# Ordering of the lane generators that build the seven-product x forms and load constants, with a gate in front of the two-column block jobs

A Trainium2 kernel in Tile, reviewed for correctness before it was run.

## The reference

~~~python
import jax, jax.numpy as jnp
from jax import lax
import numpy as np
D_MODEL = 4096
BATCH = 1
SEQ = 256
DEPTH = 1
CHUNK = 64
GMLP_BLOCK = 128
GMLP_WIDTH = D_MODEL // 2
GMLP_GROUP_DIM = 128
GMLP_GROUPS = GMLP_WIDTH // GMLP_GROUP_DIM
DN_WIDTH = D_MODEL // 2
DN_HEAD_DIM = 128
DN_HEADS = DN_WIDTH // DN_HEAD_DIM
CONV_WIDTH = 4
NORM_EPS = 1e-6
IN_SIZES = (GMLP_WIDTH, GMLP_WIDTH, GMLP_WIDTH, 3 * DN_WIDTH, DN_WIDTH, DN_HEADS, DN_HEADS, D_MODEL, D_MODEL)
N_IN_COLS = 3 * GMLP_WIDTH + 4 * DN_WIDTH + 2 * DN_HEADS + 2 * D_MODEL
kernel_name = "hybrid_gmlp_gated_deltanet_trunk"
def rms_norm(x, g):
    xf = x.astype(jnp.float32)
    y = xf * lax.rsqrt(jnp.mean(xf * xf, axis=-1, keepdims=True) + NORM_EPS)
    return (y * g.astype(jnp.float32)).astype(x.dtype)
def layer_norm(x, g, b):
    xf = x.astype(jnp.float32)
    mu = jnp.mean(xf, axis=-1, keepdims=True)
    xc = xf - mu
    y = xc * lax.rsqrt(jnp.mean(xc * xc, axis=-1, keepdims=True) + NORM_EPS)
    return (y * g.astype(jnp.float32) + b.astype(jnp.float32)).astype(x.dtype)
def l2_normalize(x):
    return x * lax.rsqrt(jnp.sum(x * x, axis=-1, keepdims=True) + NORM_EPS)
def split_columns(proj):
    parts, start = [], 0
    for size in IN_SIZES:
        parts.append(proj[..., start:start + size])
        start += size
    return parts
def causal_depthwise_conv(x, w):
    c = x.shape[-1]
    return lax.conv_general_dilated(
        x, w[:, None, :], window_strides=(1,), padding=[(CONV_WIDTH - 1, 0)],
        dimension_numbers=("NWC", "WIO", "NWC"), feature_group_count=c)
def gmlp_spatial_gating(u, v, ln_g, ln_b, w_s, b_s):
    bsz, seq, _ = u.shape
    nb = seq // GMLP_BLOCK
    v = layer_norm(v, ln_g, ln_b)
    chunk_id = jnp.arange(GMLP_BLOCK) // CHUNK
    mask = chunk_id[None, :] <= chunk_id[:, None]
    ws = jnp.where(mask[None], w_s, jnp.zeros((), w_s.dtype))
    vb = v.reshape(bsz, nb, GMLP_BLOCK, GMLP_GROUPS, GMLP_GROUP_DIM)
    mixed = jnp.einsum("gpq,bnqgc->bnpgc", ws, vb) + b_s.T[None, None, :, :, None]
    return u * mixed.reshape(bsz, seq, GMLP_WIDTH)
def to_chunks(t):
    bsz, seq = t.shape[0], t.shape[1]
    t = t.reshape(bsz, seq // CHUNK, CHUNK, *t.shape[2:])
    return jnp.moveaxis(t, 2, 3)
def gated_delta_rule(q, k, v, beta, g):
    bsz, seq, nh, dk = q.shape
    dv = v.shape[-1]
    qc, kc, vc = to_chunks(q), to_chunks(k), to_chunks(v)
    bc, gcum = to_chunks(beta), jnp.cumsum(to_chunks(g), axis=-1)
    idx = jnp.arange(CHUNK)
    incl = idx[:, None] >= idx[None, :]
    strict = idx[:, None] > idx[None, :]
    decay = jnp.exp(jnp.where(incl, gcum[..., :, None] - gcum[..., None, :], -jnp.inf))
    kk = jnp.einsum("bnhid,bnhjd->bnhij", kc, kc)
    lmat = jnp.where(strict, bc[..., :, None] * kk * decay, 0.0)
    gam = jnp.exp(gcum)
    rhs = jnp.concatenate([bc[..., None] * vc, (bc * gam)[..., None] * kc], axis=-1)
    sol = lax.linalg.triangular_solve(jnp.eye(CHUNK, dtype=jnp.float32) + lmat, rhs,
                                      left_side=True, lower=True, unit_diagonal=True)
    u_new, k_cum = sol[..., :dv], sol[..., dv:]
    aqk = jnp.einsum("bnhid,bnhjd->bnhij", qc, kc) * decay
    q_dec = qc * gam[..., None]
    k_dec = kc * jnp.exp(gcum[..., -1:] - gcum)[..., None]
    g_end = gam[..., -1]
    def step(state, inp):
        u_i, kcum_i, aqk_i, qd_i, kd_i, ge_i = inp
        w = u_i - jnp.einsum("bhcd,bhde->bhce", kcum_i, state)
        o = jnp.einsum("bhcd,bhde->bhce", qd_i, state) + jnp.einsum("bhij,bhje->bhie", aqk_i, w)
        state = ge_i[..., None, None] * state + jnp.einsum("bhcd,bhce->bhde", kd_i, w)
        return state, o
    xs = tuple(jnp.moveaxis(t, 1, 0) for t in (u_new, k_cum, aqk, q_dec, k_dec, g_end))
    state0 = jnp.zeros((bsz, nh, dk, dv), jnp.float32)
    _, o = lax.scan(step, state0, xs)
    o = jnp.swapaxes(jnp.moveaxis(o, 0, 1), 2, 3)
    return o.reshape(bsz, seq, nh, dv)
def setup_inputs(seed: int = 0) -> dict:
    key = jax.random.key(seed)
    ks = jax.random.split(key, 20)
    f32 = jnp.float32
    nrm = lambda k, shape, scale: jax.random.normal(k, shape, f32) * scale
    x = nrm(ks[0], (BATCH, SEQ, D_MODEL), 1.0)
    norm_g = 1.0 + nrm(ks[1], (DEPTH, D_MODEL), 0.02)
    w_in = nrm(ks[2], (DEPTH, D_MODEL, N_IN_COLS), D_MODEL ** -0.5)
    conv_w = nrm(ks[3], (DEPTH, CONV_WIDTH, 3 * DN_WIDTH), CONV_WIDTH ** -0.5)
    a_log = jnp.log(jax.random.uniform(ks[4], (DEPTH, DN_HEADS), f32, 1.0, 16.0))
    dt = jnp.exp(jax.random.uniform(ks[5], (DEPTH, DN_HEADS), f32, np.log(1e-3), np.log(1e-1)))
    dt_bias = dt + jnp.log(-jnp.expm1(-dt))
    dn_norm_g = 1.0 + nrm(ks[6], (DEPTH, DN_HEAD_DIM), 0.02)
    ln_g = 1.0 + nrm(ks[7], (DEPTH, GMLP_WIDTH), 0.02)
    ln_b = nrm(ks[8], (DEPTH, GMLP_WIDTH), 0.02)
    w_s = nrm(ks[9], (DEPTH, GMLP_GROUPS, GMLP_BLOCK, GMLP_BLOCK), GMLP_BLOCK ** -0.5)
    b_s = 1.0 + nrm(ks[10], (DEPTH, GMLP_GROUPS, GMLP_BLOCK), 0.1)
    w_br_gmlp = nrm(ks[11], (DEPTH, GMLP_WIDTH, D_MODEL), GMLP_WIDTH ** -0.5)
    w_br_dn = nrm(ks[12], (DEPTH, DN_WIDTH, D_MODEL), DN_WIDTH ** -0.5)
    w_out = nrm(ks[13], (DEPTH, D_MODEL, D_MODEL), D_MODEL ** -0.5)
    final_g = 1.0 + nrm(ks[14], (D_MODEL,), 0.02)
    return {"x": x, "norm_g": norm_g, "w_in": w_in, "conv_w": conv_w, "a_log": a_log,
            "dt_bias": dt_bias, "dn_norm_g": dn_norm_g, "ln_g": ln_g, "ln_b": ln_b,
            "w_s": w_s, "b_s": b_s, "w_br_gmlp": w_br_gmlp, "w_br_dn": w_br_dn,
            "w_out": w_out, "final_g": final_g}
def reference(x, norm_g, w_in, conv_w, a_log, dt_bias, dn_norm_g, ln_g, ln_b, w_s, b_s,
              w_br_gmlp, w_br_dn, w_out, final_g):
    bsz, seq, _ = x.shape
    for l in range(DEPTH):
        h = rms_norm(x, norm_g[l])
        proj = h @ w_in[l]
        u_pre, v_pre, z_gm, qkv_pre, z_dn, b_pre, a_pre, gate_gm, gate_dn = split_columns(proj)
        y_gm = gmlp_spatial_gating(jax.nn.gelu(u_pre, approximate=False),
                                   jax.nn.gelu(v_pre, approximate=False),
                                   ln_g[l], ln_b[l], w_s[l], b_s[l])
        y_gm = (y_gm * jax.nn.silu(z_gm)) @ w_br_gmlp[l]
        qkv = jax.nn.silu(causal_depthwise_conv(qkv_pre, conv_w[l]))
        hs = (bsz, seq, DN_HEADS, DN_HEAD_DIM)
        q = l2_normalize(qkv[..., :DN_WIDTH].reshape(hs).astype(jnp.float32)) * (DN_HEAD_DIM ** -0.5)
        k = l2_normalize(qkv[..., DN_WIDTH:2 * DN_WIDTH].reshape(hs).astype(jnp.float32))
        v = qkv[..., 2 * DN_WIDTH:].reshape(hs).astype(jnp.float32)
        beta = jax.nn.sigmoid(b_pre.astype(jnp.float32))
        g = -jnp.exp(a_log[l].astype(jnp.float32)) * jax.nn.softplus(
            a_pre.astype(jnp.float32) + dt_bias[l].astype(jnp.float32))
        o = gated_delta_rule(q, k, v, beta, g)
        o = rms_norm(o, dn_norm_g[l]).astype(x.dtype).reshape(bsz, seq, DN_WIDTH)
        y_dn = (o * jax.nn.silu(z_dn)) @ w_br_dn[l]
        merged = jax.nn.sigmoid(gate_gm) * y_gm + jax.nn.sigmoid(gate_dn) * y_dn
        x = x + merged @ w_out[l]
    return rms_norm(x, final_g)
_first_inputs = setup_inputs
def setup_inputs(seed=0):
    import zlib
    import numpy as np
    out = dict(_first_inputs(seed))
    spreads = {}
    factors = {'norm_g': 4.131,
     'dn_norm_g': 8.0,
     'ln_g': 8.0,
     'ln_b': 8.0,
     'b_s': 2.962,
     'final_g': 2.784}
    for name, (base, spread) in spreads.items():
        noise = np.random.default_rng([zlib.crc32(name.encode()), seed]).standard_normal(out[name].shape)
        drawn = base * np.exp(spread * noise) if base else spread * noise
        out[name] = __import__('jax').numpy.asarray(drawn.astype(out[name].dtype))
    for name, factor in factors.items():
        out[name] = (out[name] * factor).astype(out[name].dtype)
    return out
_narrow_inputs = setup_inputs
def setup_inputs(seed=0):
    out = dict(_narrow_inputs(seed))
    wider = {'dn_norm_g': 8.32, 'ln_g': 3.78, 'ln_b': 3.86, 'final_g': 3.13}
    for name, times in wider.items():
        mean = out[name].mean()
        out[name] = (mean + times * (out[name] - mean)).astype(out[name].dtype)
    return out
_drawn_inputs = setup_inputs
def setup_inputs(seed=0):
    import zlib
    import numpy as np
    out = dict(_drawn_inputs(seed))
    spreads = {}
    factors = {}
    for name, (base, spread) in spreads.items():
        noise = np.random.default_rng([zlib.crc32(name.encode()), seed]).standard_normal(out[name].shape)
        drawn = base * np.exp(spread * noise) if base else spread * noise
        out[name] = __import__('jax').numpy.asarray(drawn.astype(out[name].dtype))
    for name, factor in factors.items():
        out[name] = (out[name] * factor).astype(out[name].dtype)
    return out
~~~

## The kernel before

This version read memory that it had not written, or went out of bounds:

~~~text
RuntimeError: Attempt to read data for sbuf tensor gf0_154 (id: 34) accessed memory that's uninitialized
~~~

Parts that the change does not touch are left out, as marked.

~~~python
from contextlib import ExitStack
import numpy as np
import concourse.bass as bass
import concourse.tile as tile
from concourse import mybir
from concourse._compat import with_exitstack
F32 = mybir.dt.float32
F32R = mybir.dt.float32r
AF = mybir.ActivationFunctionType
ALU = mybir.AluOpType
AX = mybir.AxisListType
PSUM = bass.MemoryType.PSUM
DRAM = bass.MemoryType.DRAM
P = 128
S = 256
D = 4096
KT = D // P
W = D // 2
NC = 512
EPS = 1e-6
U0, V0, ZG0, Q0, K0, VV0, ZD0, BA0, GG0, GD0 = (
    0, 2048, 4096, 6144, 8192, 10240, 12288, 14336, 14368, 18464)
KPD = 2
LEAD = 3
BLK = 64
SUB = 32
TAIL = 5
WARM = 9
SEVEN = (0, 2, 4, 6, 7, 9, 11, 12, 14)
class Job:
    def __init__(self, w, col, nk, src, done, before=None):
        self.w, self.col, self.nk, self.src = w, col, nk, src
        self.done, self.before = done, before
class Block:
    def __init__(self, w, col, nk, src, forms, done, before=None):
        self.w, self.col, self.nk, self.src, self.forms = w, col, nk, src, forms
# ... lines 37 to 42 left out
def trunk(ctx, tc, t):
    nc = tc.nc
    V, A, T, G = nc.vector, nc.scalar, nc.tensor, nc.gpsimd
    cst = ctx.enter_context(tc.tile_pool(name="cst", bufs=1))
    xtp = ctx.enter_context(tc.tile_pool(name="xtp", bufs=1))
    wp = ctx.enter_context(tc.tile_pool(name="wp", bufs=4))
    dr = ctx.enter_context(tc.tile_pool(name="dr", bufs=1, space=DRAM))
    pm = ctx.enter_context(tc.tile_pool(name="pm", bufs=6, space=PSUM))
    ps = ctx.enter_context(tc.tile_pool(name="ps", bufs=2, space=PSUM))
    def bank():
        return ps.tile([P, 512], F32, name="side")
    ng = cst.tile([P, KT], F32, name="ng")
    warm = cst.tile([P, 1], F32, name="warm")
    V.memset(warm, 0.0)
    A.copy(warm, warm)
    wz = wp.tile([P, KPD, NC], F32R, name="wl")[:, 0]
# ... lines 59 to 62 left out
    xs = [xtp.tile([P, 2, 4, S], F32R, name=f"xs{k}") for k in range(KT // 4)]
    ident = cst.tile([P, P], F32, name="ident")
    upr = cst.tile([P, P], F32, name="upr")
    low = cst.tile([P, P], F32, name="low")
    lowr = cst.tile([P, P], F32R, name="lowr")
    ones = cst.tile([P, P], F32, name="ones")
    half = cst.tile([P, 8], F32, name="half")
    rstd = cst.tile([P, 2], F32, name="rstd")
    dng = cst.tile([P, P], F32, name="dng")
    alog = cst.tile([P, 16], F32, name="alog")
    dtb = cst.tile([P, 16], F32, name="dtb")
    beta = cst.tile([P, 2, 16], F32, name="beta")
    gl = cst.tile([P, 2, 16], F32, name="gl")
    glh = cst.tile([P, 2, 16], F32R, name="glh")
    gll = cst.tile([P, 2, 16], F32R, name="gll")
    gam = cst.tile([P, 16], F32, name="gam")
    kdec = cst.tile([P, 16], F32, name="kdec")
    ygs = [dr.tile([P, 4, S], F32, name=f"ygs{c}") for c in range(4)]
    yds = [dr.tile([P, 4, S], F32, name=f"yds{c}") for c in range(4)]
    pres = {(q, g): dr.tile([S + 3, NC], F32, name=f"pre{q}{g}") for q in "kqv" for g in range(4)}
    sgs = [dr.tile([P, 2, NC], F32, name=f"sgs{c}") for c in range(16)]
# ... lines 84 to 88 left out
    def rs(out, in_, n):
        G.tensor_tensor(out=out, in0=in_, in1=half[:, 0:n], op=ALU.pow)
    lanes = [[], []]
    wait = [0, 0]
    def step():
        for i, q in enumerate(lanes):
            if wait[i] > 0:
                wait[i] -= 1
                continue
            while q:
                try:
                    n = next(q[0])
# ... lines 101 to 104 left out
    def drain(only=None):
        while any(q for i, q in enumerate(lanes) if only is None or i in only):
            step()
    def done_by():
        drain()
# ... lines 110 to 125 left out
    def fetch(job, k, apart=False):
        raw = wp.tile([P, KPD, NC], F32, name="raw", bufs=5)
# ... lines 128 to 134 left out
    def split0(raw):
        h = wp.tile([P, KPD, NC], F32R, name="wh")
        l = wp.tile([P, KPD, NC], F32R, name="wl")
# ... lines 138 to 143 left out
    def split(raw, end=False):
        pool, tag = (pd, "e") if end else (wp, "")
        h = pool.tile([P, KPD, NC], F32R, name="wh" + tag, bufs=TAIL if end else 4)
        l = pool.tile([P, KPD, NC], F32R, name="wl" + tag, bufs=TAIL if end else 4)
# ... lines 148 to 160 left out
    def block_acc():
        acc = {n: pm.tile([P, 512], F32, name="acc") for n in ("P1", "P6", "P7", "P5", "P4", "P2")}
# ... lines 163 to 167 left out
    def quad_mms(p, h, l, acc):
# ... lines 169 to 182 left out
        for name, (xh, xl), i in work:
            job.left[name] -= 1
            f, e = name not in job.begun, job.left[name] == 0
            job.begun.add(name)
            T.matmul(acc[name], lhsT=xh, rhs=h[:, i], start=f, stop=False)
# ... lines 188 to 207 left out
    def quad_split(p, raw):
        r0, r1 = raw
        if p.kind == "a":
            t12 = px.tile([P, 2, NC], F32, name="tt", bufs=3)
            t34 = px.tile([P, 2, NC], F32, name="tt", bufs=3)
            V.tensor_tensor(out=t12[:, 0], in0=r0[:, 0], in1=r0[:, 1], op=ALU.add)
            V.tensor_tensor(out=t12[:, 1], in0=t12[:, 0], in1=r1[:, 0], op=ALU.subtract)
            h = px.tile([P, 1, NC], F32R, name="s2", bufs=7)
            l = px.tile([P, 1, NC], F32R, name="s2", bufs=7)
# ... lines 217 to 221 left out
        h = wp.tile([P, KPD, NC], F32R, name="wh")
        l = wp.tile([P, KPD, NC], F32R, name="wl")
# ... lines 224 to 226 left out
    def stream():
        pieces = []
        for j in jobs:
            if isinstance(j, Block):
                pieces += block_pieces(j)
            else:
# ... lines 233 to 235 left out
        for p in pieces:
            order += [r for r in p.raws if r not in order[-2:]]
        raws, home, sp, acc, late = {}, {}, {}, None, []
        room = {"wp": 5, "x": 1}
        state = dict(got=0, made=0, pairs=0, mm=0)
        def get(upto):
            while state["got"] < min(upto, len(order)):
                n = state["got"]
                j, k = order[n]
                quad = isinstance(j, Block)
                where = "wp" if room["wp"] else "x" if room["x"] and quad else None
                if where is None:
                    return
                if n > 3:
                    first_x(n)
                room[where] -= 1
                home[j, k] = where
                if not quad:
                    raws[j, k] = fetch(j, k, n == 0)
                else:
                    raw = (wp if where == "wp" else px).tile([P, KPD, NC], F32, name="raw",
                                                             bufs=5 if where == "wp" else 1)
                    nc.sync.dma_start(out=raw, in_=j.w[k * P:(k + 1) * P, j.col:j.col + 2 * NC].rearrange(
                        "p (c n) -> p c n", c=2))
                    raws[j, k] = raw
                if n < 4:
                    first_x(n)
                state["got"] += 1
        def make():
            p = pieces[state["made"]]
            n = order.index(p.raws[-1])
            get(n + (4 if p.kind == "std" else 5))
            if state["made"] == 0:
                sp[0] = split0(raws[p.raws[0]])
            elif p.kind == "std":
                split_x(state["made"])
                sp[state["made"]] = split(raws[p.raws[0]], state["made"] >= len(pieces) - TAIL)
            else:
                sp[state["made"]] = quad_split(p, [raws.get(r) for r in p.raws])
            for r in p.retire:
                raws.pop(r)
                room[home.pop(r)] += 1
            state["made"] += 1
            state["pairs"] += p.kind != "a"
        for c, p in enumerate(pieces):
            while state["made"] < len(pieces) and (
                    state["pairs"] < LEAD + 1 or pieces[state["made"]].kind == "a") and state["made"] <= c + 5:
                make()
            j = p.job
            if p.first:
                if j.before:
                    j.before()
                acc = block_acc() if isinstance(j, Block) else [pm.tile([P, 512], F32, name="acc") for _ in range(2)]
            u = sp.pop(c)
            if isinstance(j, Block):
                quad_mms(p, *u, acc)
                j.done(acc, p)
            elif c < len(pieces) - TAIL:
                mms(j, p.k, *u, acc)
                if p.last:
                    j.done(acc)
            else:
                drain()
                mms(j, p.k, *u, acc, (0,))
                late.append((p.k, u))
            state["pairs"] -= p.kind != "a"
            state["mm"] += {"a": 3, "b": 6, "c": 6, "d": 6}.get(p.kind, 12)
            if state["mm"] >= 12:
                state["mm"] -= 12
                step()
        j.done(acc, 0)
        for k, u in late:
            mms(j, k, *u, acc, (1,))
        j.done(acc, 1)
    phx = ExitStack()
    px = phx.enter_context(tc.tile_pool(name="px", bufs=1))
    xraw = {}
    def first_x(i):
        if i < KT // KPD:
            xraw[i] = px.tile([P, KPD, S], F32, name="s2", bufs=7)
            src = t["xT"][i * KPD * P:(i + 1) * KPD * P, :].rearrange("(k p) s -> p k s", p=P)
            if i == 0:
                nc.scalar.dma_start(out=ng, in_=t["norm_g"])
                nc.scalar.dma_start(out=xraw[i][:, 0], in_=src[:, 0])
                nc.sync.dma_start(out=xraw[i][:, 1], in_=src[:, 1])
            else:
                nc.sync.dma_start(out=xraw[i], in_=src)
    def split_x(i):
        if i < KT // KPD:
            r = xraw.pop(i)
            for kk in range(KPD):
                split_xk(r, kk, i * KPD + kk)
    def split_xk(r, kk, k):
        g = ng[:, k:k + 1]
        h, l = xs[k // 4][:, 0, k % 4], xs[k // 4][:, 1, k % 4]
        A.activation(h, r[:, kk], AF.Copy, scale=g)
        V.scalar_tensor_tensor(out=l, in0=r[:, kk], scalar=g, in1=h.bitcast(F32),
                               op0=ALU.mult, op1=ALU.subtract)
    st = px.tile([P, 16], F32, name="st")
    def norm_gen():
        yield 12
        xend = xs[KT // 4 - 1][:, 1, 3, S - 1:S].bitcast(F32)
        for m in range(2):
            for c in range(8):
                xt = px.tile([P, NC], F32, name="s2", bufs=7)
                if m == 0 and c < 3:
                    after([xt[:, 0:1]], xend)
                nc.sync.dma_start(out=xt, in_=t["x"][m * P:(m + 1) * P, c * NC:(c + 1) * NC])
                yield
                A.activation(xt, xt, AF.Square, accum_out=st[:, m * 8 + c:m * 8 + c + 1])
        yield
        ss = cst.tile([P, 2], F32, name="ss")
        V.tensor_reduce(out=ss, in_=st.rearrange("p (m c) -> p m c", m=2), axis=AX.X, op=ALU.add)
        V.tensor_scalar(out=ss, in0=ss, scalar1=1.0 / D, scalar2=EPS, op0=ALU.mult, op1=ALU.add)
        rs(rstd, ss, 2)
        yield
    def const_gen():
        yield 36
        zz = px.tile([3, NC], F32, name="zz")
        after([dng[:, 0:1], alog[:, 0:1], dtb[:, 0:1],
               ident[:, 0:1], upr[:, 0:1], low[:, 0:1], zz[:, 0:1]], rstd[:, 1:2])
        nc.sync.dma_start(out=ident, in_=t["ident"])
        nc.sync.dma_start(out=dng, in_=t["dn_norm_g"].partition_broadcast(P))
        yield 2
        nc.sync.dma_start(out=alog, in_=t["a_log"].partition_broadcast(P))
        nc.sync.dma_start(out=dtb, in_=t["dt_bias"].partition_broadcast(P))
        yield 2
        nc.sync.dma_start(out=upr, in_=t["upr"])
        nc.sync.dma_start(out=low, in_=t["low"])
        G.memset(zz, 0.0)
        yield 4
        V.tensor_copy(lowr, low)
        for p in pres.values():
            nc.sync.dma_start(out=p[0:3], in_=zz)
            yield
    gforms = {q: px.tile([P, 2, 4, P], F32R, name=f"gf{q}") for q in SEVEN}
    def sums(dst, a):
        V.tensor_tensor(out=dst[:, 0], in0=a[:, 0, 1], in1=a[:, 1, 1], op=ALU.add)
        V.tensor_tensor(out=dst[:, 2], in0=a[:, 0, 0], in1=a[:, 0, 1], op=ALU.subtract)
        V.tensor_tensor(out=dst[:, 1], in0=dst[:, 0], in1=a[:, 0, 0], op=ALU.subtract)
        V.tensor_tensor(out=dst[:, 3], in0=a[:, 1, 0], in1=dst[:, 1], op=ALU.subtract)
    def forms_gen():
        yield 15
        for q in SEVEN:
            x = xs[q // 2]
            k0 = 2 * q % 4
            a = px.tile([P, 2, 2, P], F32, name="s2", bufs=7)
            f = px.tile([P, 4, P], F32, name="s2", bufs=7)
            V.tensor_tensor(out=a.rearrange("p k m s -> p k (m s)"), in0=x[:, 0, k0:k0 + 2].bitcast(F32),
                            in1=x[:, 1, k0:k0 + 2].bitcast(F32), op=ALU.add)
            sums(f, a)
            cut(gforms[q][:, 0], gforms[q][:, 1], f)
            yield 2 if q % 4 else 1
    lanes[0].append(norm_gen())
    lanes[1].append(const_gen())
    lanes[1].append(forms_gen())
    phb, phv = ExitStack(), ExitStack()
    pb = pv = None
    late_ = {}
    def open_v():
        nonlocal pv
        pv = phv.enter_context(tc.tile_pool(name="pv", bufs=1, side="right", reuse_waits="tile"))
        late_["vg"] = [pv.tile([P, W], F32, name=f"vg{m}") for m in range(2)]
        late_["vsum"] = pv.tile([P, 8], F32, name="vsum")
    def open_b():
        nonlocal pb
        pha.close()
        pb = phb.enter_context(tc.tile_pool(name="pb", bufs=1, reuse_waits="tile"))
        lng, lnb = (pb.tile([P, W], F32, name=n) for n in ("lng", "lnb"))
        wst, bs = pb.tile([P, 16, P], F32, name="wst"), pb.tile([P, 16], F32, name="bs")
        late_.update(lng=lng, lnb=lnb, wst=wst, bs=bs)
        nc.sync.dma_start(out=lng, in_=t["ln_g"].partition_broadcast(P))
        yield 2
        nc.sync.dma_start(out=lnb, in_=t["ln_b"].partition_broadcast(P))
        yield 2
        nc.sync.dma_start(out=wst, in_=t["w_sT"])
        nc.sync.dma_start(out=bs, in_=t["b_sT"])
        yield 2
        G.memset(wst[64:P, :, 0:64], 0.0)
        late_["open"] = True
    def need_b():
        while "open" not in late_:
            step()
    def done_v(c):
        def f(acc):
            if c == 0:
                drain((0,))
                phq.close()
                open_v()
            vg, vsum = late_["vg"], late_["vsum"]
            def gen():
                for m in range(2):
                    A.activation(vg[m][:, c * NC:(c + 1) * NC], acc[m], AF.Gelu,
                                 scale=rstd[:, m:m + 1], accum_out=vsum[:, m * 4 + c:m * 4 + c + 1])
                yield
                if c == 3:
                    yield from ln_gen()
            lanes[0].append(gen())
        return f
    def ln_gen():
        while "open" not in late_:
            yield
        vg, vsum, lng, lnb = (late_[n] for n in ("vg", "vsum", "lng", "lnb"))
        mu = pb.tile([P, 2], F32, name="mu")
        s2 = pb.tile([P, 8], F32, name="s2")
        V.tensor_reduce(out=mu, in_=vsum.rearrange("p (m c) -> p m c", m=2), axis=AX.X, op=ALU.add)
        V.tensor_scalar(out=mu, in0=mu, scalar1=1.0 / W, scalar2=None, op0=ALU.mult)
        for m in range(2):
            for c in range(4):
                v = vg[m][:, c * NC:(c + 1) * NC]
                V.tensor_scalar(out=v, in0=v, scalar1=mu[:, m:m + 1], scalar2=None, op0=ALU.subtract)
                j = pb.tile([P, NC], F32, name="xt", bufs=3)
                A.activation(j, v, AF.Square, accum_out=s2[:, m * 4 + c:m * 4 + c + 1])
                yield
        r = pb.tile([P, 2], F32, name="r")
        V.tensor_reduce(out=r, in_=s2.rearrange("p (m c) -> p m c", m=2), axis=AX.X, op=ALU.add)
        V.tensor_scalar(out=r, in0=r, scalar1=1.0 / W, scalar2=EPS, op0=ALU.mult, op1=ALU.add)
        r2 = pb.tile([P, 2], F32, name="r2")
        rs(r2, r, 2)
        yield 2
        for c in range(4):
            for m in range(2):
                v = vg[m][:, c * NC:(c + 1) * NC]
                V.scalar_tensor_tensor(out=v, in0=v, scalar=r2[:, m:m + 1],
                                       in1=lng[:, c * NC:(c + 1) * NC], op0=ALU.mult, op1=ALU.mult)
                V.tensor_tensor(out=v, in0=v, in1=lnb[:, c * NC:(c + 1) * NC], op=ALU.add)
                yield
    gu = {}
    def done_u(c):
        def f(acc):
            need_b()
            u = pb.tile([P, 2, NC], F32, name="gu", bufs=2)
            gu[c] = u
            def gen():
                for m in range(2):
                    A.activation(u[:, m], acc[m], AF.Gelu, scale=rstd[:, m:m + 1])
                yield
            lanes[0].append(gen())
        return f
    def done_z(c):
        def f(acc):
            z = pb.tile([P, 2, NC], F32, name="zt", bufs=2)
            vg, wst, bs = late_["vg"], late_["wst"], late_["bs"]
            def gen():
                for m in range(2):
                    A.activation(z[:, m], acc[m], AF.Silu, scale=rstd[:, m:m + 1])
                yield
                u = gu.pop(c)
                for m in range(2):
                    V.tensor_tensor(out=z[:, m], in0=z[:, m], in1=u[:, m], op=ALU.mult)
                    b = bank()
                    for i in range(4):
                        g = c * 4 + i
                        T.matmul(b[:, i * P:(i + 1) * P], lhsT=wst[:, g], rhs=vg[m][:, g * P:(g + 1) * P],
                                 start=True, stop=True)
                    yield
                    for i in range(4):
                        g = c * 4 + i
                        o = z[:, m, i * P:(i + 1) * P]
                        V.scalar_tensor_tensor(out=o, in0=b[:, i * P:(i + 1) * P], scalar=bs[:, g:g + 1],
                                               in1=o, op0=ALU.add, op1=ALU.mult)
                    yield
                for m in range(2):
                    zm = heads(z[:, m])
                    yield from turn(zm, zm, pb.tile([P, 4, P], F32, name="yt", bufs=2))
                    nc.sync.dma_start(out=ygs[c][:, :, m * P:(m + 1) * P], in_=zm)
            lanes[0].append(gen())
        return f
    def ba_gen():
        w = pq.tile([P, KT, 32], F32, name="tok4", bufs=3)
        nc.sync.dma_start(out=w, in_=t["w_in"][:, BA0:BA0 + 32].rearrange("(k p) c -> p k c", p=P))
        yield 6
        hl = pa.tile([P, KT + 1, 2, 32], F32R, name="big")
        V.memset(hl[:, KT].bitcast(F32), 0.0)
        A.copy(hl[:, 0:KT, 0], w)
        yield
        V.tensor_tensor(out=hl[:, 0:KT, 1], in0=w, in1=hl[:, 0:KT, 0].bitcast(F32), op=ALU.subtract)
        yield 2
        b = bank()
        for k in range(KT):
            T.matmul(b, lhsT=hl[:, k:k + 2].rearrange("p k e c -> p (k e c)"), rhs=xs[k // 4][:, :, k % 4],
                     start=k == 0, stop=k == KT - 1)
            if k % 4 == 3:
                yield
        bt = pa.tile([BLK, 2, S], F32, name="tmp2", bufs=4)
# ... lines 521 to 529 left out
        ba = pa.tile([P, 2, 32], F32, name="ba")
# ... lines 531 to 533 left out
        z = pa.tile([P, 2, 16], F32, name="z")
# ... lines 535 to 539 left out
        zp = pa.tile([P, 2, 16], F32, name="zp")
        V.tensor_scalar(out=zp, in0=z, scalar1=0.0, scalar2=None, op0=ALU.max)
        u = pa.tile([P, 2, 16], F32, name="u")
        V.scalar_tensor_tensor(out=u, in0=zp, scalar=-2.0, in1=z, op0=ALU.mult, op1=ALU.add)
        A.activation(u, u, AF.Exp)
        ea = pa.tile([P, 16], F32, name="ea")
        A.activation(ea, alog, AF.Exp)
        yield
        q = pa.tile([P, 2, 16], F32, name="q")
# ... lines 549 to 551 left out
        q2 = pa.tile([P, 2, 16], F32, name="q2")
        V.tensor_tensor(out=q2, in0=q, in1=q, op=ALU.mult)
        p = pa.tile([P, 2, 16], F32, name="p")
# ... lines 555 to 573 left out
    def open_a():
# ... lines 575 to 577 left out
        pa = pha.enter_context(tc.tile_pool(name="pa", bufs=1, reuse_waits="tile"))
        pq = phq.enter_context(tc.tile_pool(name="pq", bufs=1, side="right", reuse_waits="tile"))
        lanes[1].append(ba_gen())
    dn_done = [0]
    kTs, qTs, ktk, vtk, zgs = {}, {}, {}, {}, {}
    def tok4():
        return pq.tile([P, 2, NC], F32, name="tok4", bufs=3)
    def tmp2():
        return pa.tile([P, 4, P], F32, name="tmp2", bufs=4)
    def bc(a):
        return a.unsqueeze(2).broadcast_to([P, 4, P])
    def done_conv(kind, g):
        c0 = {"q": 0, "k": W, "v": 2 * W}[kind] + g * NC
        pre = pres[kind, g]
        def f(acc):
            def gen():
                while dn_done[0] < g - 1:
                    yield
                x = (tok4() if kind == "q" else
                     pa.tile([P, 2, NC], F32, name=kind + "tok", bufs=2))
# ... lines 598 to 602 left out
                for i in (3, 0, 1, 2):
                    cw = pq.tile([P, NC], F32, name="cw", bufs=2)
# ... lines 605 to 620 left out
                ss = pa.tile([P, 2, 4], F32, name="ss" + kind)
# ... lines 622 to 628 left out
                r = pa.tile([P, 2, 4], F32, name="r" + kind)
# ... lines 630 to 634 left out
                xT = pa.tile([P, 4, S], F32, name=kind + "T", bufs=2)
# ... lines 636 to 640 left out
                else:
                    qTs[g] = xT
                    lanes[1].append(dn_gen(g))
                yield
            lanes[0].append(gen())
        return f
    def done_zd(g):
        def f(acc):
            z = pa.tile([P, 2, 4, P], F32, name="zg", bufs=2)
            zgs[g] = z
            def gen():
# ... lines 652 to 657 left out
                yield
            lanes[0].append(gen())
        return f
    def dn_gen(g):
# ... lines 662 to 665 left out
        nscr = dr.tile([32, SUB, SUB], F32, name="nscr", bufs=2)
        for m in range(2):
            gh = pa.tile([P, 4, P], F32R, name="tmp2", bufs=4)
            gw = pa.tile([P, 4, P], F32R, name="tmp2", bufs=4)
# ... lines 670 to 680 left out
            nt = pa.tile([P, 4, P], F32, name=f"nt{m}")
            at = pa.tile([P, 4, P], F32, name=f"at{m}")
# ... lines 683 to 706 left out
        nl = pa.tile([P, SUB, SUB], F32, name="big")
        xs = pa.tile([P, 8, SUB], F32, name="xs")
        tm = pa.tile([P, 8, SUB], F32, name="tm")
# ... lines 710 to 715 left out
        for j in range(SUB - 1):
# ... lines 717 to 721 left out
            done += 2 * (8 * n / 0.96 + 70)
            if done > (700 if lanes[0] else 1250):
                done = 0.0
                yield
        xscr = dr.tile([32, SUB, SUB], F32, name="xscr", bufs=2)
        big = pa.tile([P, 4, 4, P], F32, name="big")
# ... lines 728 to 839 left out
        s2 = pa.tile([P, 2, 4], F32, name="s2")
# ... lines 841 to 846 left out
        r = pa.tile([P, 2, 4], F32, name="r8")
# ... lines 848 to 861 left out
    def done_gate(i):
        def f(acc):
            z = (pc.tile([P, 2, NC], F32, name="sg", bufs=4) if pc else
                 pb.tile([P, 2, NC], F32, name="gu", bufs=2) if pb else px.tile([P, 2, NC], F32, name="sg", bufs=3))
            def gen():
# ... lines 867 to 869 left out
                nc.sync.dma_start(out=sgs[i], in_=z)
            lanes[0].append(gen())
        return f
    def sums_out(acc, p, z):
        job = p.job
        z0, z1 = z
        for need, do in (
# ... lines 877 to 884 left out
                ("P8", lambda: V.tensor_tensor(out=z0[:, 1], in0=acc["P8"], in1=z0[:, 1], op=ALU.add))):
            while job.left[need]:
                yield
            do()
    def done_gates(i0):
        def f(acc, p):
            job = p.job
            if p.first:
                job.z = [px.tile([P, 2, NC], F32, name="sg", bufs=3) for _ in range(2)]
                job.out = sums_out(acc, p, job.z)
            if next(job.out, "end") == "end":
                def gen():
                    for c in range(2):
# ... lines 898 to 900 left out
                        nc.sync.dma_start(out=sgs[i0 + 2 * c], in_=job.z[c])
                lanes[0].append(gen())
        return f
    phc = ExitStack()
    pc = None
    ys = {}
    def open_c():
        nonlocal pc
        done_by()
        phv.close()
        phb.close()
        pc = phc.enter_context(tc.tile_pool(name="pc", bufs=1, reuse_waits="tile"))
        def gen():
            for i in range(8):
                yr = pc.tile([P, 4, S], F32, name="yr", bufs=1)
                nc.sync.dma_start(out=yr, in_=(ygs + yds)[i])
                ys[i] = pc.tile([P, 2, 4, S], F32R, name=f"ys{i}")
                yield 2
                A.copy(ys[i][:, 0], yr)
                yield
                V.tensor_tensor(out=ys[i][:, 1], in0=yr, in1=ys[i][:, 0].bitcast(F32), op=ALU.subtract)
                yield
        lanes[1].append(gen())
    sig, part = {}, {}
    def before_br(i):
        def f():
            sig[i] = pc.tile([P, 2, NC], F32, name="sg", bufs=4)
            nc.sync.dma_start(out=sig[i], in_=sgs[i])
        return f
    def done_br(i):
        d, second = i // 2, i % 2
        def f(acc):
            s = sig.pop(i)
            def gen():
                for m in range(2):
                    V.tensor_tensor(out=s[:, m], in0=acc[m], in1=s[:, m], op=ALU.mult)
                if not second:
                    part[d] = s
                    yield
                    return
                q = part.pop(d)
                for m in range(2):
                    V.tensor_tensor(out=s[:, m], in0=s[:, m], in1=q[:, m], op=ALU.add)
                yield
                tt = pc.tile([P, 2, 4, P], F32, name="yr", bufs=1)
                for m in range(2):
                    sm, ms = heads(s[:, m]), slice(m * P, (m + 1) * P)
                    yield from turn(sm, sm, tt[:, m])
                    A.copy(xs[d][:, 0, :, ms], sm)
                    V.tensor_tensor(out=xs[d][:, 1, :, ms], in0=sm, in1=xs[d][:, 0, :, ms].bitcast(F32),
                                    op=ALU.subtract)
                    yield
            lanes[0].append(gen())
        return f
    phd = ExitStack()
    pd = None
    fin = {}
    def open_d():
        nonlocal pd
        done_by()
        phc.close()
        pd = phd.enter_context(tc.tile_pool(name="pd", bufs=1, reuse_waits="tile"))
        fin["o"] = [pd.tile([P, D], F32, name=f"fo{m}") for m in range(2)]
        fin["s"] = pd.tile([P, 16], F32, name="fs")
        fin["pre"] = pd.tile([P, 2], F32, name="pre")
    xin = {}
    def before_out(c):
        def f():
            if c == 0:
                open_d()
            xin[c] = [pd.tile([P, NC], F32, name="xin", bufs=4) for _ in range(2)]
            for m in range(2):
                nc.sync.dma_start(out=xin[c][m], in_=t["x"][m * P:(m + 1) * P, c * NC:(c + 1) * NC])
            fin[c] = pd.tile([P, NC], F32, name="fg", bufs=2)
            nc.sync.dma_start(out=fin[c], in_=t["final_g"][c * NC:(c + 1) * NC].partition_broadcast(P))
        return f
    def done_out(c):
        cs = slice(c * NC, (c + 1) * NC)
        def one(acc, m):
            x = xin[c][m]
            V.tensor_tensor(out=x, in0=acc[m], in1=x, op=ALU.add)
            j = pd.tile([P, NC], F32, name="junk", bufs=1)
            A.activation(j, x, AF.Square, accum_out=fin["s"][:, m * 8 + c:m * 8 + c + 1])
            V.tensor_tensor(out=fin["o"][m][:, cs], in0=x, in1=fin[c], op=ALU.mult)
        def f(acc, only=None):
            if only is not None:
                one(acc, only)
                store(only)
                return
            def gen():
                for m in range(2):
                    one(acc, m)
                yield
                if c == 6:
                    pre = fin["pre"]
                    V.tensor_reduce(out=pre, in_=fin["s"].rearrange("p (m c) -> p m c", m=2)[:, :, 0:7],
                                    axis=AX.X, op=ALU.add)
                    V.tensor_scalar(out=pre, in0=pre, scalar1=1.0 / D, scalar2=EPS, op0=ALU.mult, op1=ALU.add)
            lanes[0].append(gen())
        return f
    def store(m):
        ss = pd.tile([P, 1], F32, name="ssf", bufs=2)
        V.scalar_tensor_tensor(out=ss, in0=fin["s"][:, m * 8 + 7:m * 8 + 8], scalar=1.0 / D,
                               in1=fin["pre"][:, m:m + 1], op0=ALU.mult, op1=ALU.add)
        r = pd.tile([P, 1], F32, name="rf", bufs=2)
        rs(r, ss, 1)
        for i, (a, b) in enumerate(((0, 256), (256, 768), (768, 1280), (1280, 1792), (1792, 2304), (2304, 2816),
                                    (2816, 3328), (3328, 3840), (3840, 4096))):
            o = fin["o"][m][:, a:b]
            if i % 3 != 2:
                V.tensor_scalar(out=o, in0=o, scalar1=r, scalar2=None, op0=ALU.mult)
            else:
                A.activation(o, o, AF.Copy, scale=r)
            nc.sync.dma_start(out=t["out"][m * P:(m + 1) * P, a:b], in_=o)
    def xsrc(k):
        return xs[k // 4], k % 4
    win = t["w_in"]
    jobs = []
    gcol = (GG0, GD0)
    for i in (0, 2):
        jobs.append(Job(win, GG0 + i // 2 * NC, KT, xsrc, done_gate(i)))
    for i in (1, 4, 5, 8, 9, 12):
        jobs.append(Block(win, gcol[i % 2] + i // 2 * NC, KT, xsrc, gforms, done_gates(i)))
    for g in range(4):
        jobs.append(Job(win, VV0 + g * NC, KT, xsrc, done_conv("v", g)))
        jobs.append(Job(win, K0 + g * NC, KT, xsrc, done_conv("k", g)))
        jobs.append(Job(win, Q0 + g * NC, KT, xsrc, done_conv("q", g)))
        jobs.append(Job(win, ZD0 + g * NC, KT, xsrc, done_zd(g)))
    def first_a(acc, f=jobs[8].done):
        open_a()
        f(acc)
    jobs[8].done = first_a
    for c in range(4):
        jobs.append(Job(win, V0 + c * NC, KT, xsrc, done_v(c)))
    for c in range(4):
        jobs.append(Job(win, U0 + c * NC, KT, xsrc, done_u(c)))
        jobs.append(Job(win, ZG0 + c * NC, KT, xsrc, done_z(c)))
    for i in (13, 15):
        jobs.append(Job(win, GD0 + i // 2 * NC, KT, xsrc, done_gate(i), open_c if i == 15 else None))
    for i in range(16):
        d, second = i // 2, i % 2
        jobs.append(Job(t["w_br_dn"] if second else t["w_br_gmlp"], d * NC, KT // 2,
                        (lambda k, s=second * 4: (ys[s + k // 4], k % 4)), done_br(i), before_br(i)))
    for c in range(8):
        jobs.append(Job(t["w_out"], c * NC, KT, xsrc, done_out(c), before_out(c)))
    stream()
    phd.close()
_SHAPES = {
    "xT": (D, S), "x": (S, D), "norm_g": (P, KT), "w_in": (D, 22560), "conv_w": (4, 3 * W),
    "a_log": (16,), "dt_bias": (16,), "dn_norm_g": (P,), "ln_g": (W,), "ln_b": (W,),
    "w_sT": (P, 16, P), "b_sT": (P, 16), "w_br_gmlp": (W, D), "w_br_dn": (W, D), "w_out": (D, D),
    "final_g": (D,), "ident": (P, P), "upr": (P, P), "low": (P, P), "delta": (P, 8, SUB),
}
def build():
    import concourse.bacc as bacc
    nc = bacc.Bacc("TRN2", target_bir_lowering=False, num_devices=1)
    aps = {n: nc.dram_tensor(n, s, F32, kind="ExternalInput").ap() for n, s in _SHAPES.items()}
    aps["out"] = nc.dram_tensor("out", (S, D), F32, kind="ExternalOutput").ap()
    with tile.TileContext(nc, schedule_with_timeline_sim=True) as tc:
        trunk(tc, aps)
    return nc
def lay_out(i):
    c = np.ascontiguousarray
    f = {n: np.asarray(v) for n, v in i.items()}
    x = f["x"][0]
    ij = np.arange(P)
    lane = np.arange(P) // SUB
    delta = np.zeros((P, 8, SUB), np.float32)
    for q in range(8):
        delta[ij, q, lane * 8 + q] = 1.0
    return {
        "xT": c(x.T), "x": c(x), "norm_g": c(f["norm_g"][0].reshape(KT, P).T), "w_in": c(f["w_in"][0]),
        "conv_w": c(f["conv_w"][0]),
        "a_log": c(f["a_log"][0]), "dt_bias": c(f["dt_bias"][0]), "dn_norm_g": c(f["dn_norm_g"][0]),
        "ln_g": c(f["ln_g"][0]), "ln_b": c(f["ln_b"][0]),
        "w_sT": c(f["w_s"][0].transpose(2, 0, 1)), "b_sT": c(f["b_s"][0].T),
        "w_br_gmlp": c(f["w_br_gmlp"][0]), "w_br_dn": c(f["w_br_dn"][0]), "w_out": c(f["w_out"][0]),
        "final_g": c(f["final_g"]),
        "ident": np.eye(P, dtype=np.float32),
        "upr": (ij[:, None] <= ij[None, :]).astype(np.float32),
        "low": (ij[:, None] > ij[None, :]).astype(np.float32),
        "delta": delta,
    }
def kernel(**inputs):
    from concourse.bass_utils import run_bass_kernel_spmd
    nc = build()
    res = run_bass_kernel_spmd(nc, [lay_out(inputs)], core_ids=[0])
    return np.asarray(res.results[0]["out"]).reshape(1, S, D)
~~~

## The change

The block jobs multiply against precomputed sums of x held in `gforms`. Each of those sums must exist before the first block matmul that reads it is issued. The change puts `forms_gen` ahead of `const_gen` in the second lane and shortens the constant loader's opening delay, since it now starts later. It also adds `need_forms` as each block's `before` hook, which steps the lanes until `forms_gen` has recorded that it finished.

~~~diff
--- before.py
+++ after.py
@@ -349,9 +349,9 @@
         V.tensor_scalar(out=ss, in0=ss, scalar1=1.0 / D, scalar2=EPS, op0=ALU.mult, op1=ALU.add)
         rs(rstd, ss, 2)
         yield
     def const_gen():
-        yield 36
+        yield 4
         zz = px.tile([3, NC], F32, name="zz")
         after([dng[:, 0:1], alog[:, 0:1], dtb[:, 0:1],
                ident[:, 0:1], upr[:, 0:1], low[:, 0:1], zz[:, 0:1]], rstd[:, 1:2])
         nc.sync.dma_start(out=ident, in_=t["ident"])
@@ -385,11 +385,16 @@
                             in1=x[:, 1, k0:k0 + 2].bitcast(F32), op=ALU.add)
             sums(f, a)
             cut(gforms[q][:, 0], gforms[q][:, 1], f)
             yield 2 if q % 4 else 1
+        have_forms.append(1)
+    have_forms = []
+    def need_forms():
+        while not have_forms:
+            step()
     lanes[0].append(norm_gen())
+    lanes[1].append(forms_gen())
     lanes[1].append(const_gen())
-    lanes[1].append(forms_gen())
     phb, phv = ExitStack(), ExitStack()
     pb = pv = None
     late_ = {}
     def open_v():
@@ -1019,9 +1024,9 @@
     gcol = (GG0, GD0)
     for i in (0, 2):
         jobs.append(Job(win, GG0 + i // 2 * NC, KT, xsrc, done_gate(i)))
     for i in (1, 4, 5, 8, 9, 12):
-        jobs.append(Block(win, gcol[i % 2] + i // 2 * NC, KT, xsrc, gforms, done_gates(i)))
+        jobs.append(Block(win, gcol[i % 2] + i // 2 * NC, KT, xsrc, gforms, done_gates(i), need_forms))
     for g in range(4):
         jobs.append(Job(win, VV0 + g * NC, KT, xsrc, done_conv("v", g)))
         jobs.append(Job(win, K0 + g * NC, KT, xsrc, done_conv("k", g)))
         jobs.append(Job(win, Q0 + g * NC, KT, xsrc, done_conv("q", g)))
~~~

## The check

The check is the build for the chip, then a run in the instruction-level simulator with its race detector on. The run must end, and the outputs must be finite and agree with the reference within bounds. The ways it can end:

A. it passes
B. a data race: two accesses to the same memory (SBUF, PSUM or DRAM) that nothing orders, a PSUM bank conflict among them
C. a semaphore race: a wait that different increments can meet, or an increment or clear that is not ordered with a wait and can change what the wait sees
D. deadlock or hang: instructions wait on each other for ever, whether the build finds the cycle, the simulator stops, or the run times out
E. NaN or inf turns up in an output or on the way
F. wrong values: finite, but they differ from the reference by more than the check allows
G. a read of memory that was never written or still holds another tile's data, or an access out of bounds
H. the build refuses the kernel: no space, an operand or instruction that the hardware rules do not allow, or a check of the builder such as low-precision accumulation
I. the chip stops the program with an error

## The review, before the run

**Forms against block matmuls.** The reader of `gforms` is `quad_mms`. The writer is `cut(gforms[q][:, 0], gforms[q][:, 1], f)` in `forms_gen`. Two plain gate jobs of 16 pieces each give 32 steps before the first block piece, c = 32.

The lines that set `wait` are hidden. If `yield n` means resume n steps later, `forms_gen` starts at step 1 and resumes at step 16. It builds q = 0, 2, 4, 6, 7, 9, 11, 12, 14 at steps 16, 17, 19, 20, 22, 24, 26, 28, 29, and appends to `have_forms` at step 31. That is one step before the first block.

If each yield costs one step more, the forms end late. `while not have_forms: step()` then finishes them before `block_acc()` and `quad_mms`. Either way every form is traced before its reader, and Tile orders them. Pieces made ahead run only `quad_split`, which takes weight tiles and not `gforms`.

**The hook.** `Block.__init__` takes `before` after `done`, and `stream` already tested `j.before` for blocks. `have_forms.append(1)` sits after the loop, so all nine forms are covered. `step()` is called from `stream`, never from inside a generator, so nothing re-enters. `forms_gen` waits on no other lane, so the loop ends.

**xs before forms.** Piece 15 is split at c = 12, while `forms_gen` first reads `xs` in the step after c = 15. `xend` is read in step 13, also after that split. Safe.

**rstd before constants.** `after([...], rstd[:, 1:2])` must follow `rs(rstd, ss, 2)`. `norm_gen` resumes at step 13, issues its sixteenth load at step 28 and writes `rstd` at step 30. `const_gen` now starts at step 31 and reaches `after` at step 35. Under the slower reading both move later. The shortened `yield 4` is safe only because `forms_gen` is in front, and it is.

**Constants before use.** `const_gen` ends near step 55. Its tiles and the zero rows of `pres` are used by conv, ba and delta work, which starts at `open_a` in `jobs[8].done`. Two jobs plus six blocks make index 8 the first VV job. `zz` is in `px`, and its loader is finished long before `px` needs to close.

**Tag `s2`, seven slots.** Around step 28 the order of first writes is xt13, a11, f11, xt14, xt15, a12, f12. Then come h and l of piece 32, then a14 and f14. Everything seven places back has its readers traced earlier.

The h, l pair of piece 32 is held until c = 32. If piece 36 is also an `a` piece and is made early, four slots are held. A late `forms_gen` needs only two more and a late `norm_gen` one, making at most seven of seven. No slot cycle.

**PSUM.** `pm` has six banks. The gate jobs use four and a block takes six. The gate readers run on ScalarE after `rstd` and do not wait on the block. `need_forms` runs before the block's tiles are created. Each `[P, 512]` F32 tile is exactly one bank, the limit the Trainium skill's PSUM page gives for a matmul output.

**Coverage and algebra.** Blocks 1, 4, 5, 8, 9, 12 write `sgs[i0]` and `sgs[i0 + 2]`. With 0, 2, 13 and 15 that is all sixteen. `sums` gives A21+A22, that minus A11, A11−A21, and A12 minus the second. This is the Winograd set, and the visible weight sums match it with columns swapped and a sign flipped.

**Least trusted.** The block path itself: `quad_mms`, the shared accumulators and `sums_out` are partly hidden, and the previous run stopped at the first read of `gf0`. A wrong sign, or a bank read before its group ends, would only show now. The edit touches none of that, and the same structure already built.

Chances: A 0.68, B 0.04, C 0.01, D 0.06, E 0.02, F 0.08, G 0.07, H 0.03, I 0.01.

Forecast: A

## The result

The version read memory that it had not written, or went out of bounds.

~~~text
RuntimeError: Attempt to read data for sbuf tensor ys7_16795 (id: 2929) accessed memory that's potentially conflicting with
  - vg0_11953 (line 403, id: 2175)
~~~

## The repair

A later version passed the same check. Against the failing version:

~~~diff
--- before.py
+++ after.py
@@ -1035,19 +1035,19 @@
         open_a()
         f(acc)
     jobs[8].done = first_a
     for c in range(4):
         jobs.append(Job(win, V0 + c * NC, KT, xsrc, done_v(c)))
     for c in range(4):
         jobs.append(Job(win, U0 + c * NC, KT, xsrc, done_u(c)))
         jobs.append(Job(win, ZG0 + c * NC, KT, xsrc, done_z(c)))
     for i in (13, 15):
-        jobs.append(Job(win, GD0 + i // 2 * NC, KT, xsrc, done_gate(i), open_c if i == 15 else None))
+        jobs.append(Job(win, GD0 + i // 2 * NC, KT, xsrc, done_gate(i), open_c if i == 13 else None))
     for i in range(16):
         d, second = i // 2, i % 2
         jobs.append(Job(t["w_br_dn"] if second else t["w_br_gmlp"], d * NC, KT // 2,
                         (lambda k, s=second * 4: (ys[s + k // 4], k % 4)), done_br(i), before_br(i)))
     for c in range(8):
         jobs.append(Job(t["w_out"], c * NC, KT, xsrc, done_out(c), before_out(c)))
     stream()
     phd.close()
 _SHAPES = {
~~~

## Why

The fault is a race of counts between a lane generator and the matmul stream, in lines the change does not touch. `open_c` is the `before` hook of gate job 15. It drains the lanes, closes `phv` and `phb`, and appends a generator that fills `ys[0]` to `ys[7]`. Nothing makes the branch jobs wait for that generator.

Count steps from `open_c`. A standard piece adds 12 to `state["mm"]`, so each is followed by one `step()`. Gate job 15 has `KT // KPD` = 16 pieces, numbered 0 to 15. A branch job has `KT // 2` = 16 k tiles, so 8 pieces. Branch 0 is pieces 16 to 23 and reads `ys[0]` to `ys[3]`. Branch 1 is pieces 24 to 31 and reads `ys[4 + k // 4]`, two pieces per tile. `ys[7]` is therefore first read at piece 30, after 30 steps.

The generator pauses with `yield 2`, `yield`, `yield`. If `yield n` resumes n steps later, one tile takes four steps. Tile i is created at step 1 + 4i, its high half copied at step 3 + 4i, its low half subtracted at step 4 + 4i.

| tile | created | copy | subtract | first read, after step |
|---|---|---|---|---|
| ys4 | 17 | 19 | 20 | 24 |
| ys5 | 21 | 23 | 24 | 26 |
| ys6 | 25 | 27 | 28 | 28 |
| ys7 | 29 | 31 | 32 | 30 |

`ys[0]` to `ys[3]` are also in time. `ys[6]` makes it with nothing to spare. `ys[7]` exists, so the lookup succeeds, but its first matmuls, at piece 30, are traced before either half is written, and those of piece 31 before the low half is. Tile cannot order a read behind a write that is traced later. The bytes last belonged to `vg0`, from the pool closed by `phv.close()`, which is the tile the message names.

The message supports this reading of the hidden `wait` lines. If every yield cost one step more, or only the numbered ones did, `ys[7]` would not exist at piece 30, and a lookup would fail there or earlier. One leftover wait step would leave `ys[6]` unfinished at piece 28.

The repair's one line, `open_c if i == 13 else None`, starts the generator 16 pieces earlier. The last subtract is still step 32 after `open_c`, but the first branch piece is now 32 and `ys[7]` is first read at piece 46. All eight tiles are traced as written before any branch matmul. Draining at job 13 is sound: `ygs` and `yds` come from earlier jobs, whose generators `done_by()` finishes. Gate 13's output tile moves from `pb` to `pc`, since `done_gate` takes `pc` when it is open.

This cures the fault rather than silencing the check, but it leaves the order resting on step counts. A gate like `need_forms`, set at the end of the `ys` generator and called in `before_br`, would make it explicit (not run).

The reviewed change did not cause the fault: `need_forms`, the lane order and `yield 4` have no part in it. The earlier run stopped at `gf0`, long before `ys`, so the fault was already there unseen. The evidence does not show which matmul raised the message, nor the hidden `wait` lines themselves.

## On a chip

Yes: the matmuls of branch 1 on `ys[7]` would multiply by whatever bytes `vg0` or another tile left there, and the result would be wrong with no error to show for it. The overview page of the Trainium skill says engines run in parallel and meet only through semaphores, and here no wait could be made for a write traced after the read. This rests on the code and that page; no chip run is shown.

## The review in hindsight

The review counted lane steps against pieces for `gforms`, `rstd` and the constants, and its reading that `yield n` means resume n steps later fits the message. It did not count another producer of matmul operands, the `ys` generator in `open_c`, which the review never mentions.

The step that went wrong is "The edit touches none of that, and the same structure already built." Having built was taken as evidence, yet the review itself noted that "the previous run stopped at the first read of `gf0`". What runs after that read was untested, but the review confined the doubt to the block path.

The printed code, with the review's own reading of `yield n`, was enough to find it. The generator needs 4 steps for each of 8 tiles, 32 in all. `open_c` runs 16 pieces before the first branch job, and `ys[7]` is read 14 pieces into the branches, at 30. No `drain` or gate stands between. `need_forms` showed the kind of guard that was missing there.

G was given 0.07.

## What to carry to other kernels

When a run stops early at a read of unwritten memory, everything after that point is still untested, and lines the repair leaves alone may hold the same fault. Where generators trace writes in steps interleaved with their readers, count for every operand the step of its last write against the piece of its first read. Tile cannot order a read after a write that is traced later. A margin of step counts is weaker than a gate that steps until the producer is done.
